# A change to a kernel

A Trainium2 kernel in Tile. Each change is traced through the code before it is run; then its result is given, and at the end why.

## The inputs

From the reference program:

~~~python
D_MODEL = 2048
BATCH = 1
SEQ = 1024
DEPTH = 1
D_MIX = D_MODEL
RWKV_W = D_MIX // 2
HGRN_W = D_MIX - RWKV_W
RWKV_HEAD = 64
RWKV_HEADS = RWKV_W // RWKV_HEAD
HGRN_EXPAND = 128
HGRN_HEADS = HGRN_W // HGRN_EXPAND
HGRN_DV = HGRN_W // HGRN_HEADS
DECAY_LORA = 96
A_LORA = 96
CHUNK = 64
NORM_EPS = 1e-6
LNX_EPS = 64e-5
N_RWKV_COLS = 4 * RWKV_W + DECAY_LORA + A_LORA
N_HGRN_COLS = 4 * HGRN_W
N_IN = N_RWKV_COLS + N_HGRN_COLS
kernel_name = "hymba_rwkv7_hgrn2_layer"
_first_inputs = setup_inputs
_narrow_inputs = setup_inputs
_drawn_inputs = setup_inputs
def setup_inputs(seed: int = 0) -> dict:
    key = jax.random.key(seed)
    ks = jax.random.split(key, 20)
    f32 = jnp.float32
    nrm = lambda k, s, sc: (jax.random.normal(k, s, f32) * sc)
    return {
        "x": nrm(ks[0], (BATCH, SEQ, D_MODEL), 1.0),
        "norm_g": 1.0 + nrm(ks[1], (DEPTH, D_MODEL), 0.02),
        "w_in": nrm(ks[2], (DEPTH, D_MODEL, N_IN), D_MODEL ** -0.5),
        "mu": jax.random.uniform(ks[3], (DEPTH, N_RWKV_COLS), f32, 0.0, 1.0),
        "w0": jax.random.uniform(ks[4], (DEPTH, RWKV_W), f32, -4.0, 0.0),
        "w2": nrm(ks[5], (DEPTH, DECAY_LORA, RWKV_W), 0.1),
        "a0": nrm(ks[6], (DEPTH, RWKV_W), 0.1),
        "a2": nrm(ks[7], (DEPTH, A_LORA, RWKV_W), 0.1),
        "k_k": 0.85 + nrm(ks[8], (DEPTH, RWKV_W), 0.02),
        "k_a": 1.0 + nrm(ks[9], (DEPTH, RWKV_W), 0.02),
        "r_k": nrm(ks[10], (DEPTH, RWKV_HEADS, RWKV_HEAD), 0.1),
        "lnx_w": 1.0 + nrm(ks[11], (DEPTH, RWKV_W), 0.02),
        "lnx_b": nrm(ks[12], (DEPTH, RWKV_W), 0.01),
        "hgrn_norm_g": 1.0 + nrm(ks[13], (DEPTH, HGRN_W), 0.02),
        "lb_param": nrm(ks[14], (DEPTH + 1, HGRN_W), 0.1),
        "w_out": nrm(ks[15], (DEPTH, D_MIX, D_MODEL), D_MIX ** -0.5),
        "final_g": 1.0 + nrm(ks[16], (D_MODEL,), 0.02),
    }
def setup_inputs(seed=0):
    import zlib
    import numpy as np
    out = dict(_first_inputs(seed))
    spreads = {}
    factors = {'a0': 4.554,
     'k_k': 8.0,
     'k_a': 8.0,
     'lnx_w': 8.0,
     'lnx_b': 8.0,
     'hgrn_norm_g': 7.459,
     'final_g': 2.899}
    for name, (base, spread) in spreads.items():
        noise = np.random.default_rng([zlib.crc32(name.encode()), seed]).standard_normal(out[name].shape)
        drawn = base * np.exp(spread * noise) if base else spread * noise
        out[name] = __import__('jax').numpy.asarray(drawn.astype(out[name].dtype))
    for name, factor in factors.items():
        out[name] = (out[name] * factor).astype(out[name].dtype)
    return out
def setup_inputs(seed=0):
    out = dict(_narrow_inputs(seed))
    wider = {'k_k': 11.39,
     'k_a': 3.76,
     'lnx_w': 5.09,
     'lnx_b': 10.34,
     'hgrn_norm_g': 4.25,
     'final_g': 3.26}
    for name, times in wider.items():
        mean = out[name].mean()
        out[name] = (mean + times * (out[name] - mean)).astype(out[name].dtype)
    return out
def setup_inputs(seed=0):
    import zlib
    import numpy as np
    out = dict(_drawn_inputs(seed))
    spreads = {}
    factors = {}
    for name, (base, spread) in spreads.items():
        noise = np.random.default_rng([zlib.crc32(name.encode()), seed]).standard_normal(out[name].shape)
        drawn = base * np.exp(spread * noise) if base else spread * noise
        out[name] = __import__('jax').numpy.asarray(drawn.astype(out[name].dtype))
    for name, factor in factors.items():
        out[name] = (out[name] * factor).astype(out[name].dtype)
    return out
~~~

## The kernel

This version passes the check below.

~~~python
import math
from contextlib import ExitStack
import numpy as np
import concourse.bass as bass
import concourse.tile as tile
from concourse import mybir
F32 = mybir.dt.float32
F32R = mybir.dt.float32r
U8 = mybir.dt.uint8
AF = mybir.ActivationFunctionType
ALU = mybir.AluOpType
AX = mybir.AxisListType
P = 128
T = 1024
D = 2048
W = 1024
HT = 512
NK = D // P
NP = 8
LORA = 96
KS = 8
C0 = math.exp(-0.5)
NORM_EPS = 1e-6
LNX_EPS = 64e-5
R0, K0, V0, G0, WD0, AD0 = 0, W, 2 * W, 3 * W, 4 * W, 4 * W + LORA
HQ0 = 4 * W + 2 * LORA
HF0, HI0, HG0 = HQ0 + W, HQ0 + 2 * W, HQ0 + 3 * W
VMU, VW0, VA0, VKK, VKA, VRK, VLW, VLB, VHN, VLP, VMWD, VMAD, NVEC = (
    0, 32, 40, 48, 56, 64, 72, 80, 88, 96, 112, 113, 114,
)
CID, CBU, CPB, CPK, CBO, CO2, CRS, CIQ, NCST = 0, 128, 256, 512, 768, 896, 898, 1410, 1666
LEVELS = (1, 2, 4, 8, 16, 32)
def shape_constants():
    c = np.zeros((P, NCST), np.float32)
    p = np.arange(P)
    c[:, CID : CID + P] = np.eye(P)
    hs, ss = (p // 32) % 2, 32 * (p // 64) + p % 32
    c[:, CBU : CBU + P] = hs[:, None] == (p // 64)[None, :]
    t = np.arange(64)
    for base, s in ((CPB, ss), (CPK, p % 64)):
        le = s[:, None] <= t[None, :]
        lt = s[:, None] < t[None, :]
        c[:, base : base + 256] = np.concatenate([le, lt, lt, le], axis=1)
    c[:, CBO : CBO + P] = (p // 64)[:, None] == (p // 64)[None, :]
    c[:, CO2 : CO2 + 2] = (p // 64)[:, None] == np.arange(2)[None, :]
    c[:, CRS : CRS + HT] = (np.arange(HT) % 64 != 0)[None, :]
    q = p // 32
    iq = np.arange(8)[None, :, None] + 8 * q[:, None, None] == np.arange(32)[None, None, :]
    c[:, CIQ : CIQ + 256] = iq.reshape(P, 256)
    m = np.zeros((P, P + 64 * len(LEVELS)), np.uint8)
    m[:, :P] = np.eye(P)
    u = np.arange(64)
    for l, b in enumerate(LEVELS):
        lo = 2 * b * (u // b)
        m[:, P + 64 * l : P + 64 * (l + 1)] = (p[:, None] >= lo) & (p[:, None] < lo + b)
    return c, m
class Layer:
    def __init__(self, ctx, tc):
        self.tc, self.nc = tc, tc.nc
        self.cp = ctx.enter_context(tc.tile_pool(name="const", bufs=1))
        self.ps = ctx.enter_context(tc.tile_pool(name="ps", bufs=1, space=bass.MemoryType.PSUM))
        self.dr = ctx.enter_context(tc.tile_pool(name="dr", bufs=1, space=bass.MemoryType.DRAM))
    def constants(self, cst, msk, vecs):
        nc, cp = self.nc, self.cp
        self.cst = cp.tile([P, CIQ], F32, name="cst")
        self.csrc = cst
        self.msk = cp.tile([P, P + 64 * len(LEVELS)], U8, name="msk")
        self.vec = cp.tile([P, NVEC], F32, name="vec")
        nc.sync.dma_start(out=self.vec, in_=vecs)
        nc.sync.dma_start(out=self.cst, in_=cst[:, 0:CIQ])
        nc.sync.dma_start(out=self.msk, in_=msk)
        self.ident = self.cst[:, CID : CID + P]
        self.mhalf = cp.tile([P, 8], F32, name="mhalf")
        nc.vector.memset(self.mhalf, -0.5)
        v = self.vec
        self.omu = cp.tile([P, 34], F32, name="omu")
        nc.vector.tensor_scalar(self.omu[:, 0:32], v[:, VMU : VMU + 32], -1.0, 1.0, op0=ALU.mult, op1=ALU.add)
        nc.vector.tensor_scalar(self.omu[:, 32:34], v[:, VMWD : VMWD + 2], -1.0, 1.0, op0=ALU.mult, op1=ALU.add)
        self.hw0 = cp.tile([P, NP], F32, name="hw0")
        self.ha0 = cp.tile([P, NP], F32, name="ha0")
        self.hka = cp.tile([P, NP], F32, name="hka")
        self.oka = cp.tile([P, NP], F32, name="oka")
        self.hhn = cp.tile([P, NP], F32, name="hhn")
        for dst, off in ((self.hw0, VW0), (self.ha0, VA0), (self.hka, VKA), (self.hhn, VHN)):
            nc.vector.tensor_scalar_mul(dst, v[:, off : off + NP], 0.5)
        nc.vector.tensor_scalar(self.oka, self.hka, -1.0, 1.0, op0=ALU.mult, op1=ALU.add)
        l0, l1 = v[:, VLP : VLP + NP], v[:, VLP + NP : VLP + 2 * NP]
        mx = cp.tile([P, NP], F32, name="lbmx")
        e = cp.tile([P, 2, NP], F32, name="lbe")
        nc.vector.tensor_tensor(mx, l0, l1, op=ALU.max)
        nc.vector.tensor_tensor(e[:, 0, :], l0, mx, op=ALU.subtract)
        nc.vector.tensor_tensor(e[:, 1, :], l1, mx, op=ALU.subtract)
        nc.scalar.activation(e, e, AF.Exp)
        nc.vector.tensor_tensor(mx, e[:, 0, :], e[:, 1, :], op=ALU.add)
        nc.vector.reciprocal(mx, mx)
        lb = cp.tile([P, NP], F32, name="lb")
        nc.vector.tensor_tensor(lb, e[:, 0, :], mx, op=ALU.mult)
        self.fm = cp.tile([P, NP], F32, name="fm")
        self.fc = cp.tile([P, NP], F32, name="fc")
        nc.vector.tensor_scalar(self.fm, lb, -0.5, 0.5, op0=ALU.mult, op1=ALU.add)
        nc.vector.tensor_tensor(self.fc, lb, self.fm, op=ALU.add)
    def scan_state(self, ctx):
        nc = self.nc
        self.sp = ctx.enter_context(self.tc.tile_pool(name="scan", bufs=1))
        sp = self.sp
        self.S = sp.tile([P, NP, P], F32, name="S")
        self.HS = sp.tile([P, NP, P], F32, name="HS")
        self.carry = sp.tile([P, 34], F32, name="carry")
        self.AT = sp.tile([P, 4, P], F32, name="AT")
        self.Ep = sp.tile([P, 8, 65], F32, name="Ep")
        self.Bb = sp.tile([P, 8, P], F32, name="Bb")
        self.Kb = sp.tile([P, 8, P], F32, name="Kb")
        self.Vt = sp.tile([P, 8, P], F32, name="Vt")
        self.TT = sp.tile([P, 8, P], F32, name="TT")
        self.Pb = sp.tile([64, 8, 64], F32, name="Pb")
        self.Xh = sp.tile([64, 8, 64], F32, name="Xh")
        for t in (self.S, self.HS, self.AT, self.Bb, self.Kb, self.Vt, self.TT, self.Pb, self.Xh):
            nc.gpsimd.memset(t, 0.0)
        nc.gpsimd.memset(self.Ep[:, :, 0:1], 1.0)
    def psum(self, tag, bufs):
        return self.ps.tile([P, 512], F32, name=tag, tag=tag, bufs=bufs)
    def pg(self):
        return self.psum("g", 2)
    def pm(self):
        return self.psum("m", 3)
    def pc(self):
        return self.psum("c", 3)
    def tmp(self, name, bufs=1, n=HT, parts=P, tag=None):
        return self.sp.tile([parts, n], F32, name=name, tag=tag or name, bufs=bufs)
    def shifted(self, dst, ps, col, mu, half, rows=P):
        nc = self.nc
        s = self.tmp("shift", 2, HT + 1)
        nc.scalar.activation(s[:rows, 1:], ps[:rows, :], AF.Copy, scale=mu[:rows])
        if half == 0:
            nc.gpsimd.memset(s[:rows, 0:1], 0.0)
            nc.gpsimd.tensor_copy(self.carry[:rows, col : col + 1], s[:rows, HT : HT + 1])
        else:
            nc.gpsimd.tensor_copy(s[:rows, 0:1], self.carry[:rows, col : col + 1])
        nc.vector.scalar_tensor_tensor(
            dst, ps[:rows, :], self.omu[:rows, col : col + 1], s[:rows, 0:HT], op0=ALU.mult, op1=ALU.add
        )
    def rwkv_evac(self, which, i, half, ps):
        nc = self.nc
        mu = self.vec[:, VMU + 8 * which + i : VMU + 8 * which + i + 1]
        t = self.tmp(("r_", "k_", "v_", "g_")[which], (1, 1, 1, 2)[which])
        self.shifted(t, ps, 8 * which + i, mu, half)
        if which == 3:
            th = self.tmp("th", 2)
            nc.scalar.activation(th, t, AF.Tanh, scale=0.5)
            nc.vector.scalar_tensor_tensor(t, th, 1.0, t, op0=ALU.add, op1=ALU.mult)
        return t
    def hgrn_evac(self, which, i, ps):
        nc = self.nc
        if which == 0:
            th = self.tmp("th", 2)
            nc.scalar.activation(th, ps, AF.Tanh, scale=0.5)
            f = self.tmp("hf")
            nc.vector.tensor_scalar(
                f, th, self.fm[:, i : i + 1], self.fc[:, i : i + 1], op0=ALU.mult, op1=ALU.add
            )
            k = self.tmp("hk")
            nc.vector.tensor_scalar(k, f, -1.0, 1.0, op0=ALU.mult, op1=ALU.add)
            return f, k
        if which == 1:
            q = self.sp.tile([P, 4, 192], F32, name="hq", tag="hq")
            nc.scalar.copy(q[:, :, 0:P], ps.rearrange("p (c t) -> p c t", c=4))
            return q
        if which == 2:
            v = self.tmp("hv")
            nc.scalar.copy(v, ps)
            return v
        th = self.tmp("th", 2)
        nc.scalar.activation(th, ps, AF.Tanh, scale=0.5)
        g = self.tmp("hg")
        nc.vector.scalar_tensor_tensor(g, th, 1.0, ps, op0=ALU.add, op1=ALU.mult)
        return g
    def hgrn_scan(self, i, half, f, k, q, v, g, y):
        nc, ident = self.nc, self.ident
        nch = 4
        cs = [slice(c * P, (c + 1) * P) for c in range(nch)]
        pt = self.pm()
        for c in range(nch):
            nc.tensor.transpose(pt[:, cs[c]], v[:, cs[c]], ident)
        vt = self.tmp("hvt")
        nc.scalar.copy(vt, pt)
        qp = self.tmp("hqp")
        nc.vector.tensor_tensor(
            qp.rearrange("p (c t) -> p c t", c=nch), q[:, :, 0:P], f.rearrange("p (c t) -> p c t", c=nch), op=ALU.mult
        )
        nc.scalar.copy(q[:, :, P:192], qp.rearrange("p (c u e) -> p c u e", c=nch, e=2)[:, :, :, 1])
        yield
        yield
        AT = self.AT
        for c0 in (0, 2):
            pl = self.pm()
            plv = pl[:, 0:384].rearrange("p (c n) -> p c n", c=2)
            for c in (0, 1):
                nc.tensor.matmul(plv[:, c, :], lhsT=k[:, cs[c0 + c]], rhs=q[:, c0 + c, :], start=True, stop=True)
            nc.vector.copy_predicated(
                AT[:, c0 : c0 + 2, :], self.msk[:, 0:P].unsqueeze(1).broadcast_to([P, 2, P]), plv[:, :, 0:P]
            )
            nc.vector.copy_predicated(
                AT[:, c0 : c0 + 2, :].rearrange("p c (u e) -> p c u e", e=2)[:, :, :, 1],
                self.msk[:, P : P + 64].unsqueeze(1).broadcast_to([P, 2, 64]),
                plv[:, :, P:192],
            )
            yield
        tot = f
        for l in range(1, 8):
            b = 1 << l
            h = b // 2
            n = HT // b
            tv = tot.rearrange("p (n e) -> p n e", e=2)
            kv = k.rearrange("p (n e j) -> p n e j", e=2, j=h)
            qv = qp.rearrange("p (n e j) -> p n e j", e=2, j=h)
            nc.vector.tensor_tensor(
                kv[:, :, 0, :], kv[:, :, 0, :], tv[:, :, 1:2].broadcast_to([P, n, h]), op=ALU.mult
            )
            nc.vector.tensor_tensor(
                qv[:, :, 1, :], qv[:, :, 1, :], tv[:, :, 0:1].broadcast_to([P, n, h]), op=ALU.mult
            )
            nt = self.sp.tile([P, n], F32, name=f"tot{b}")
            nc.vector.tensor_tensor(nt, tv[:, :, 0], tv[:, :, 1], op=ALU.mult)
            tot = nt
            yield
            yield
            if b == P:
                break
            pl = self.pm()
            rows = P if b < 64 else 64
            for c in range(nch):
                nc.tensor.matmul(
                    pl[:rows, c * 64 : (c + 1) * 64],
                    lhsT=k[:, c * P : c * P + rows],
                    rhs=qp[:, cs[c]].rearrange("p (n e j) -> p n e j", e=2, j=b)[:, :, 1, :],
                    start=True,
                    stop=True,
                )
            if b < 64:
                m = self.msk[:, P + 64 * l : P + 64 * (l + 1)]
                nc.vector.copy_predicated(
                    AT.rearrange("p c (n e j) -> p c n e j", e=2, j=b)[:, :, :, 1, :],
                    m.rearrange("p (n j) -> p n j", j=b).unsqueeze(1).broadcast_to([P, nch, 64 // b, b]),
                    pl[:, 0:256].rearrange("p (c n j) -> p c n j", c=nch, j=b),
                )
            else:
                nc.scalar.copy(AT[0:64, :, 64:P], pl[0:64, 0:256].rearrange("p (c j) -> p c j", c=nch))
            yield
        pk = self.pm()
        for c in range(nch):
            nc.tensor.transpose(pk[:, cs[c]], k[:, cs[c]], ident)
        kt = self.tmp("hkt", tag="hq")
        nc.scalar.copy(kt, pk)
        yield
        yield
        psu = self.pm()
        for c in range(nch):
            nc.tensor.matmul(psu[:, cs[c]], lhsT=kt[:, cs[c]], rhs=vt[:, cs[c]], start=True, stop=True)
        st = self.sp.tile([P, 3, P], F32, name="hst")
        S0 = self.HS[:, i, :]
        s3 = self.sp.tile([P, P], F32, name="hs3")
        states = [S0, st[:, 0, :], st[:, 1, :], st[:, 2, :], s3]
        for c in range(nch):
            nc.vector.scalar_tensor_tensor(
                states[c + 1], states[c], tot[:, c : c + 1], psu[:, cs[c]], op0=ALU.mult, op1=ALU.add
            )
        yield
        yield
        po = self.pm()
        for c in range(nch):
            nc.tensor.matmul(po[:, cs[c]], lhsT=AT[:, c, :], rhs=vt[:, cs[c]], start=True, stop=False)
            nc.tensor.matmul(po[:, cs[c]], lhsT=qp[:, cs[c]], rhs=states[c], start=False, stop=True)
        nc.gpsimd.tensor_copy(S0, s3)
        ss = self.tmp("hss", 1, 8)
        sq = self.tmp("th", 2)
        for c in range(nch):
            nc.scalar.activation(sq[:, cs[c]], po[:, cs[c]], AF.Square, accum_out=ss[:, c : c + 1])
        nc.gpsimd.tensor_scalar(ss[:, 0:nch], ss[:, 0:nch], 1.0 / P, NORM_EPS, op0=ALU.mult, op1=ALU.add)
        nc.gpsimd.tensor_tensor(ss[:, 4 : 4 + nch], ss[:, 0:nch], self.mhalf[:, 0:nch], op=ALU.pow)
        yield
        yield
        yield
        yield
        on = self.tmp("on", tag="hv")
        for c in range(nch):
            nc.scalar.activation(on[:, cs[c]], po[:, cs[c]], AF.Copy, scale=ss[:, 4 + c : 5 + c])
        yield
        yield
        pt = self.pm()
        for c in range(nch):
            nc.tensor.transpose(pt[:, cs[c]], on[:, cs[c]], ident)
        yt = self.tmp("yt", tag="hf")
        nc.vector.scalar_tensor_tensor(yt, pt, self.hhn[:, i : i + 1], g, op0=ALU.mult, op1=ALU.mult)
        nc.sync.dma_start(out=y, in_=yt)
    def rwkv_scan(self, i, half, r, k, v, g, thwd, adm, w2, a2, lsc, xsc, y):
        nc, sp, ident, cst = self.nc, self.sp, self.ident, self.cst
        Ep, Bb, Kb, Vt, TT = self.Ep, self.Bb, self.Kb, self.Vt, self.TT
        col = slice(i * P, (i + 1) * P)
        one = lambda tile_, off=0: tile_[:, off + i : off + i + 1]
        ch = lambda x: x.rearrange("p (c t) -> p c t", t=64)
        wa = sp.tile([LORA, 2, P], F32, name="wa")
        nc.sync.dma_start(out=wa[:, 0, :], in_=w2[:, col])
        nc.sync.dma_start(out=wa[:, 1, :], in_=a2[:, col])
        kk = self.tmp("kk")
        nc.scalar.activation(kk, k, AF.Copy, scale=one(self.vec, VKK))
        ksq = self.tmp("ksq")
        nc.scalar.activation(ksq, kk, AF.Square)
        yield
        yield
        yield
        pz = self.pm()
        nc.tensor.matmul(pz, lhsT=wa[:, 0, :], rhs=thwd, start=True, stop=True)
        thw = self.tmp("th", 2)
        nc.scalar.activation(thw, pz, AF.Tanh, scale=0.5, bias=one(self.hw0))
        nc.vector.tensor_scalar_add(thw, thw, 1.0)
        G = self.tmp("G", tag="km")
        nc.vector.tensor_tensor_scan(G, cst[:, CRS : CRS + HT], thw, initial=0.0, op0=ALU.mult, op1=ALU.add)
        nc.scalar.activation(Ep[:, :, 1:65], ch(G), AF.Exp, scale=-0.5 * C0)
        Em = self.tmp("Em")
        nc.scalar.activation(Em, G, AF.Exp, scale=0.5 * C0)
        yield
        pz = self.pm()
        nc.tensor.matmul(pz, lhsT=wa[:, 1, :], rhs=adm, start=True, stop=True)
        tha = self.tmp("th", 2)
        nc.scalar.activation(tha, pz, AF.Tanh, scale=0.5, bias=one(self.ha0))
        yield
        pn = self.pm()
        for c in range(8):
            nc.tensor.matmul(
                pn[0:64, 2 * c : 2 * c + 2], lhsT=ksq[:, 64 * c : 64 * c + 64], rhs=cst[:, CO2 : CO2 + 2],
                start=True, stop=True,
            )
        D2 = self.tmp("D2", 1, 8)
        for b in (0, 1):
            for h in (0, 1):
                nc.vector.tensor_scalar(
                    D2[64 * b + 32 * h : 64 * b + 32 * h + 32, :],
                    pn[32 * b : 32 * b + 32, h : 16 : 2],
                    1e-24, -2.0, op0=ALU.max, op1=ALU.mult,
                )
        nc.vector.reciprocal(D2, D2)
        yield
        AR = sp.tile([P, 4, 4, 64], F32, name="AR")
        par = lambda x: x.rearrange("p (j e t) -> p j e t", e=2, t=64)
        Ev = Ep.rearrange("p (j e) t -> p j e t", e=2)
        nc.vector.tensor_tensor(AR[:, :, 1:3, :], par(kk), Ev[:, :, :, 0:64], op=ALU.mult)
        yield
        km = self.tmp("km")
        nc.vector.tensor_scalar(km, tha, one(self.hka), one(self.oka), op0=ALU.mult, op1=ALU.add)
        nc.vector.tensor_tensor(km, km, k, op=ALU.mult)
        yield
        ab = k
        nc.vector.scalar_tensor_tensor(ab, tha, 1.0, kk, op0=ALU.add, op1=ALU.mult)
        yield
        for h in (0, 1):
            hp = slice(64 * h, 64 * h + 64)
            nc.vector.tensor_tensor(
                Bb.rearrange("p c (b h t) -> p c b h t", b=2, h=2)[hp, :, :, h, :],
                ab.rearrange("p (c b t) -> p c b t", b=2, t=32)[hp],
                Em.rearrange("p (c b t) -> p c b t", b=2, t=32)[hp],
                op=ALU.mult,
            )
            yield
        nc.vector.tensor_tensor(AR[:, :, 0:4:3, :], par(r), Ev[:, :, :, 1:65], op=ALU.mult)
        yield
        PB = sp.tile([P, 8, P], F32, name="PB")
        PBv = PB.rearrange("p (j e) t -> p j (e t)", e=2)
        for q in (0, 1):
            yield
            pp = self.pm()
            for c in range(4 * q, 4 * q + 4):
                nc.tensor.matmul(
                    pp[:, (c % 4) * P : (c % 4 + 1) * P], lhsT=Bb[:, c, :],
                    rhs=AR[:, c // 2, 2 * (c % 2) : 2 * (c % 2) + 2, :], start=True, stop=True,
                )
            for c in range(4 * q, 4 * q + 4):
                nc.vector.scalar_tensor_tensor(
                    PB[:, c, :], pp[:, (c % 4) * P : (c % 4 + 1) * P], D2[:, c : c + 1],
                    cst[:, CPB + (c % 2) * P : CPB + (c % 2 + 1) * P], op0=ALU.mult, op1=ALU.mult,
                )
        yield
        for b in (0, 1):
            for h in (0, 1):
                rows = slice(64 * b + 32 * h, 64 * b + 32 * h + 32)
                for e in (0, 1):
                    nc.sync.dma_start(
                        out=lsc[b, e::2, h, :, :].rearrange("j s t -> s j t"),
                        in_=PBv[rows, :, 64 + 64 * e + 32 * b : 96 + 64 * e + 32 * b],
                    )
        L = sp.tile([P, 32, 32], F32, name="L")
        for q in range(4):
            nc.sync.dma_start(out=L[32 * q : 32 * q + 32], in_=lsc.rearrange("b c h s t -> (b c h) s t"))
        X = sp.tile([P, 8, 32], F32, name="X")
        nc.sync.dma_start(out=X.rearrange("p j t -> p (j t)"), in_=self.csrc[:, CIQ : CIQ + 256])
        for h in (0, 1):
            hp = slice(64 * h, 64 * h + 64)
            nc.vector.tensor_tensor(Kb[hp, :, 64 * h : 64 * h + 64], ch(km)[hp], ch(Em)[hp], op=ALU.mult)
            yield
        for q in (0, 1):
            pt = self.pm()
            for c in range(4 * q, 4 * q + 4):
                nc.tensor.transpose(pt[0:64, (c % 4) * P : (c % 4 + 1) * P], v[:, 64 * c : 64 * c + 64], ident)
            for h in (0, 1):
                nc.scalar.copy(
                    Vt[64 * h : 64 * h + 64, 4 * q : 4 * q + 4, 64 * h : 64 * h + 64],
                    pt[0:64, :].rearrange("p (c h n) -> p c h n", c=4, h=2)[:, :, h, :],
                )
            yield
        PK = sp.tile([P, 8, P], F32, name="PK")
        for q in (0, 1):
            pp = self.pm()
            for c in range(4 * q, 4 * q + 4):
                nc.tensor.matmul(
                    pp[:, (c % 4) * P : (c % 4 + 1) * P], lhsT=Kb[:, c, :],
                    rhs=AR[:, c // 2, 2 * (c % 2) : 2 * (c % 2) + 2, :], start=True, stop=True,
                )
            nc.vector.tensor_tensor(
                PK[:, 4 * q : 4 * q + 4, :].rearrange("p (j e) t -> p j (e t)", e=2),
                pp.rearrange("p (j x) -> p j x", j=2),
                cst[:, CPK : CPK + 256].unsqueeze(1).broadcast_to([P, 2, 256]),
                op=ALU.mult,
            )
            yield
        rk = self.tmp("ksq")
        nc.vector.scalar_tensor_tensor(rk, km, one(self.vec, VRK), r, op0=ALU.mult, op1=ALU.mult)
        for h in (0, 1):
            for e in (0, 1):
                nc.scalar.copy(
                    self.Pb[32 * h : 32 * h + 32, e::2, 32 * h : 32 * h + 32],
                    PBv[32 * h : 32 * h + 32, :, 96 + 64 * e : 128 + 64 * e],
                )
        yield
        yield
        pb = self.pm()
        nc.tensor.matmul(pb, lhsT=cst[:, CBO : CBO + P], rhs=rk, start=True, stop=True)
        bv = self.tmp("bv", tag="Em")
        nc.vector.tensor_tensor(bv, pb, v, op=ALU.mult)
        nc.scalar.activation(bv, bv, AF.Identity, bias=one(self.vec, VLB))
        yield
        Kt = sp.tile([P, 8, P], F32, name="Kt")
        for q in (0, 1):
            pt = self.pm()
            for c in range(4 * q, 4 * q + 4):
                nc.tensor.transpose(pt[:, (c % 4) * P : (c % 4 + 1) * P], Kb[:, c, :], ident)
            nc.scalar.copy(Kt[:, 4 * q : 4 * q + 4, :], pt.rearrange("p (c n) -> p c n", c=4))
            yield
        nc.gpsimd.memset(L.rearrange("p s t -> p (s t)")[:, 0:1024:33], 1.0)
        for t in range(1, 32):
            w = sp.tile([P, 8, 32], F32, name="Xw")
            nc.vector.tensor_tensor(
                w[:, :, 0 : t + 1], X[:, :, 0 : t + 1],
                L[:, 0 : t + 1, t].unsqueeze(1).broadcast_to([P, 8, t + 1]), op=ALU.mult,
            )
            nc.vector.tensor_reduce(X[:, :, t : t + 1], w[:, :, 0 : t + 1], axis=AX.X, op=ALU.add)
            if t % SUB == SUB - 1:
                yield
        for q in range(4):
            nc.sync.dma_start(
                out=xsc.rearrange("b c h s t -> (b c h) s t")[:, 8 * q : 8 * q + 8, :], in_=X[32 * q : 32 * q + 32]
            )
        Xl = sp.tile([64, 8, 32], F32, name="Xl", tag="X")
        for h in (0, 1):
            nc.sync.dma_start(out=Xl[32 * h : 32 * h + 32], in_=xsc[0, :, h].rearrange("c s t -> s c t"))
            nc.sync.dma_start(
                out=self.Xh[32 * h : 32 * h + 32, :, 32 * h : 32 * h + 32],
                in_=xsc[1, :, h].rearrange("c s t -> s c t"),
            )
        for b in (0, 1):
            for e in (0, 1):
                ab0 = 64 * (1 - e) + 32 * b
                for h in (0, 1):
                    nc.sync.dma_start(
                        out=TT[ab0 : ab0 + 32, e::2, 64 * b + 32 * h : 64 * b + 32 * h + 32],
                        in_=xsc[b, e::2, h].rearrange("c s t -> s c t"),
                    )
        Bt = sp.tile([P, 8, P], F32, name="Bt", tag="L")
        for q in (0, 1):
            pt = self.pm()
            for c in range(4 * q, 4 * q + 4):
                nc.tensor.transpose(pt[:, (c % 4) * P : (c % 4 + 1) * P], Bb[:, c, :], ident)
            for c in range(4 * q, 4 * q + 4):
                nc.scalar.activation(
                    Bt[:, c, :], pt[:, (c % 4) * P : (c % 4 + 1) * P], AF.Copy, scale=D2[:, c : c + 1]
                )
            yield
            yield
        for _ in range(XWAIT):
            yield
        Xt = sp.tile([64, 8, 32], F32, name="Xt", tag="Xw")
        nc.vector.transpose(Xt.rearrange("p c t -> p (c t)"), Xl.rearrange("p c t -> p (c t)"))
        yield
        yield
        p1 = self.pm()
        for c in range(8):
            nc.tensor.matmul(
                p1[0:64, 32 * c : 32 * c + 32], lhsT=self.Pb[:, c, :], rhs=Xt[:, c, :], start=True, stop=True
            )
        Y1 = sp.tile([64, 8, 32], F32, name="Y1", tag="X")
        nc.scalar.copy(Y1, p1[0:64, 0:256].rearrange("p (c t) -> p c t", c=8))
        yield
        yield
        p2 = self.pm()
        for c in range(8):
            nc.tensor.matmul(
                p2[0:32, 64 * c : 64 * c + 64], lhsT=Y1[:, c, :], rhs=self.Xh[:, c, :], start=True, stop=True
            )
        for e in (0, 1):
            nc.scalar.copy(
                TT[64 * (1 - e) : 64 * (1 - e) + 32, e::2, 64:P],
                p2[0:32, :].rearrange("p (j e t) -> p j e t", e=2, t=64)[:, :, e, :],
            )
        yield
        Y = sp.tile([P, 4, P], F32, name="Y", tag="kk")
        S = self.S[:, i, :]
        for c in range(8):
            e = c % 2
            yr = slice(64 * e, 64 * e + 64)
            wc = Ep[:, c, 64:65]
            ps = self.pc()
            nc.tensor.matmul(ps[:, 0:P], lhsT=PK[:, c, :], rhs=Vt[:, c, :], start=True, stop=False)
            nc.tensor.matmul(ps[:, 0:P], lhsT=AR[:, c // 2, 2 * e : 2 * e + 2, :], rhs=S, start=False, stop=True)
            R = sp.tile([P, P], F32, name="R", bufs=2)
            nc.vector.tensor_copy(R, ps[:, 0:P])
            SW = sp.tile([P, P], F32, name="SW", bufs=2)
            nc.scalar.activation(SW, S, AF.Copy, scale=wc)
            yield
            pu = self.pc()
            nc.tensor.matmul(pu[:, 0:P], lhsT=TT[:, c, :], rhs=R, start=True, stop=True)
            U = sp.tile([P, P], F32, name="U", bufs=2)
            nc.vector.tensor_tensor(U, pu[:, 0:P], cst[:, CBU : CBU + P], op=ALU.mult)
            pq = self.pc()
            nc.tensor.matmul(pq[:, 0:P], lhsT=Kt[:, c, :], rhs=Vt[:, c, :], start=True, stop=False)
            yield
            nc.tensor.matmul(pq[:, 0:P], lhsT=Bt[:, c, :], rhs=U, start=False, stop=True)
            nc.vector.scalar_tensor_tensor(S, pq[:, 0:P], wc, SW, op0=ALU.mult, op1=ALU.add)
            nc.tensor.matmul(ps[:, P : 2 * P], lhsT=PB[:, c, :], rhs=U, start=True, stop=True)
            nc.vector.tensor_tensor(Y[yr, c // 2, :], ps[yr, P : 2 * P], R[yr, :], op=ALU.add)
            yield
        Yg = Y.rearrange("p j (h n) -> p (j h) n", h=2)
        st = self.sp.tile([P, 3, 8], F32, name="gn")
        nc.vector.tensor_reduce(st[:, 0, :].unsqueeze(2), Yg, axis=AX.X, op=ALU.add)
        nc.gpsimd.tensor_scalar_mul(st[:, 0, :], st[:, 0, :], 1.0 / 64)
        yield
        yield
        nc.vector.tensor_tensor(Yg, Yg, st[:, 0, :].unsqueeze(2).broadcast_to([P, 8, 64]), op=ALU.subtract)
        sq = self.tmp("th", 2)
        nc.scalar.activation(sq, Y.rearrange("p j n -> p (j n)"), AF.Square)
        yield
        yield
        nc.vector.tensor_reduce(st[:, 1, :].unsqueeze(2), sq.rearrange("p (g n) -> p g n", n=64), axis=AX.X, op=ALU.add)
        nc.gpsimd.tensor_scalar(st[:, 1, :], st[:, 1, :], 1.0 / 64, LNX_EPS, op0=ALU.mult, op1=ALU.add)
        nc.gpsimd.tensor_tensor(st[:, 2, :], st[:, 1, :], self.mhalf, op=ALU.pow)
        yield
        yield
        yield
        nc.vector.tensor_tensor(Yg, Yg, st[:, 2, :].unsqueeze(2).broadcast_to([P, 8, 64]), op=ALU.mult)
        yield
        yield
        pt = self.pm()
        for j in range(4):
            nc.tensor.transpose(pt[:, j * P : (j + 1) * P], Y[:, j, :], ident)
        yt = self.tmp("yt", tag="r_")
        nc.vector.scalar_tensor_tensor(yt, pt, one(self.vec, VLW), bv, op0=ALU.mult, op1=ALU.add)
        nc.vector.scalar_tensor_tensor(yt, yt, 0.5, g, op0=ALU.mult, op1=ALU.mult)
        nc.sync.dma_start(out=y, in_=yt)
    def split(self, hi, lo, src):
        nc = self.nc
        nc.scalar.copy(hi, src)
        nc.vector.tensor_tensor(lo, src, hi.bitcast(F32), op=ALU.subtract)
    def weights(self, blocks):
        self.blocks, self.block, self.edge = blocks, 0, 0
        self.raws, self.parts = [], []
    def feed(self, part):
        nc, wp = self.nc, self.wp
        per, end = NK // KH, len(self.blocks) * (NK // KH)
        ahead = min(part + DAHEAD, max(part, self.edge) + SAHEAD - 1, end)
        while len(self.raws) * (KS // KH) < ahead:
            w, col, n = self.blocks[len(self.raws) // (NK // KS)]
            kb = len(self.raws) % (NK // KS)
            raw = wp.tile([P, KS, P], F32, name="raw", bufs=RAWB)
            nc.sync.dma_start(
                out=raw[:, :, 0:n],
                in_=w[kb * KS * P : (kb + 1) * KS * P, col : col + n].rearrange("(k p) c -> p k c", p=P),
            )
            self.raws.append(raw)
        while len(self.parts) < min(part + SAHEAD, end):
            m = len(self.parts)
            n = self.blocks[m // per][2]
            raw = self.raws[m // (KS // KH)]
            k0 = (m % (KS // KH)) * KH
            hi = wp.tile([P, KH, P], F32R, name="whi", bufs=WB)
            lo = wp.tile([P, KH, P], F32R, name="wlo", bufs=WB)
            self.split(hi[:, :, 0:n], lo[:, :, 0:n], raw[:, k0 : k0 + KH, 0:n])
            self.parts.append((hi, lo))
    def gemm(self, xs, evac):
        nc = self.nc
        n = self.blocks[self.block][2]
        ps = self.pg()
        for m in range(NK // KH):
            part = self.block * (NK // KH) + m
            self.feed(part)
            hi, lo = self.parts[part]
            for k in range(KH):
                kk = m * KH + k
                x = xs[kk]
                nc.tensor.matmul(ps[0:n, :], lhsT=hi[:, k, 0:n], rhs=x[:, 0, :], start=kk == 0, stop=False)
                nc.tensor.matmul(ps[0:n, :], lhsT=hi[:, k, 0:n], rhs=x[:, 1, :], start=False, stop=False)
                nc.tensor.matmul(ps[0:n, :], lhsT=lo[:, k, 0:n], rhs=x[:, 0, :], start=False, stop=kk == NK - 1)
                if kk == EVAC and self.evac:
                    self.evac()
                    self.evac = None
                self.step()
        self.block += 1
        if self.evac:
            self.evac()
        self.evac = lambda: evac(ps)
    def step(self):
        for s in list(self.scans):
            if next(s, self) is self:
                self.scans.remove(s)
    def rstd(self, ss, n, count):
        nc = self.nc
        nc.gpsimd.tensor_scalar(ss, ss, 1.0 / count, NORM_EPS, op0=ALU.mult, op1=ALU.add)
        nc.gpsimd.tensor_tensor(ss, ss, self.mhalf[:, 0:n], op=ALU.pow)
    def x_slots(self):
        return [self.xp.tile([P, 2, HT], F32R, name="xs", tag="xs", bufs=NK) for _ in range(NK)]
    def prep(self, x, ng, half):
        nc, wp = self.nc, self.wp
        xv = x[half * HT : (half + 1) * HT, :].rearrange("(a p) d -> p a d", p=P)
        ss = self.cp.tile([P, 2, 4], F32, name="xss", bufs=2)
        for a in range(4):
            for b in range(2):
                xr = wp.tile([P, KS * P], F32, name="raw", tag="raw", bufs=RAWB)
                nc.sync.dma_start(out=xr, in_=xv[:, a, b * KS * P : (b + 1) * KS * P])
                nc.scalar.activation(xr, xr, AF.Square, accum_out=ss[:, b, a : a + 1])
                self.step()
        rs = self.cp.tile([P, 4], F32, name="xrs", bufs=2)
        nc.gpsimd.tensor_tensor(rs, ss[:, 0, :], ss[:, 1, :], op=ALU.add)
        self.rstd(rs, 4, D)
        xs = self.x_slots()
        for k2 in range(NK // 2):
            xr = wp.tile([P, 4, 2 * P], F32, name="raw", tag="raw", bufs=RAWB)
            nc.sync.dma_start(out=xr, in_=xv[:, :, k2 * 2 * P : (k2 + 1) * 2 * P])
            nc.vector.tensor_tensor(xr, xr, rs.unsqueeze(2).broadcast_to([P, 4, 2 * P]), op=ALU.mult)
            for j in range(2):
                k = 2 * k2 + j
                pt = self.pm()
                for a in range(4):
                    nc.tensor.transpose(pt[:, a * P : (a + 1) * P], xr[:, a, j * P : (j + 1) * P], self.ident)
                g = ng[:, k : k + 1]
                nc.scalar.activation(xs[k][:, 0, :], pt, AF.Copy, scale=g)
                nc.vector.scalar_tensor_tensor(
                    xs[k][:, 1, :], pt, g, xs[k][:, 0, :].bitcast(F32), op0=ALU.mult, op1=ALU.subtract
                )
                self.step()
        return xs
    def mixed(self, ysc, half):
        nc, wp = self.nc, self.wp
        xs = self.x_slots()
        for k2 in range(NK // 2):
            yr = wp.tile([P, 2, HT], F32, name="raw", tag="raw", bufs=RAWB)
            nc.sync.dma_start(
                out=yr, in_=ysc[2 * k2 : 2 * k2 + 2, :, half * HT : (half + 1) * HT].rearrange("k p t -> p k t")
            )
            for j in range(2):
                self.split(xs[2 * k2 + j][:, 0, :], xs[2 * k2 + j][:, 1, :], yr[:, j, :])
        return xs
    def out_evac(self, op, h, ss, fg, j, ps):
        nc = self.nc
        ot = op.tile([P, HT], F32, name="ot", bufs=2)
        nc.scalar.copy(ot, ps)
        def rest():
            yield
            yield
            pt = self.pm()
            for a in range(4):
                nc.tensor.transpose(pt[:, a * P : (a + 1) * P], ot[:, a * P : (a + 1) * P], self.ident)
            hv = h[:, :, j * P : (j + 1) * P]
            nc.vector.tensor_tensor(hv, hv, pt.rearrange("p (a c) -> p a c", a=4), op=ALU.add)
            if j % 4 == 3:
                yield
                for a in range(4):
                    sq = op.tile([P, HT], F32, name="sq", bufs=2)
                    hc = h[:, a, (j - 3) * P : (j + 1) * P]
                    nc.scalar.activation(sq, hc, AF.Square, accum_out=ss[:, j // 4, a : a + 1])
                    nc.vector.tensor_tensor(hc, hc, fg[:, (j - 3) * P : (j + 1) * P], op=ALU.mult)
                    yield
        self.scans.append(rest())
    def out_proj(self, op, x, xs, fg, out, half):
        nc = self.nc
        rows = slice(half * HT, (half + 1) * HT)
        h = op.tile([P, 4, D], F32, name="h")
        nc.sync.dma_start(out=h, in_=x[rows, :].rearrange("(a p) d -> p a d", p=P))
        ss = op.tile([P, 4, 4], F32, name="hss")
        for j in range(NK):
            self.gemm(xs, lambda ps, j=j: self.out_evac(op, h, ss, fg, j, ps))
        def finish():
            rs = op.tile([P, 4], F32, name="hrs")
            nc.vector.tensor_reduce(rs.unsqueeze(2), ss.rearrange("p j a -> p a j"), axis=AX.X, op=ALU.add)
            self.rstd(rs, 4, D)
            yield
            for a in range(4):
                if a % 2:
                    nc.scalar.activation(h[:, a, :], h[:, a, :], AF.Copy, scale=rs[:, a : a + 1])
                else:
                    nc.vector.tensor_scalar_mul(h[:, a, :], h[:, a, :], rs[:, a : a + 1])
                nc.sync.dma_start(out=out[rows, :][a * P : (a + 1) * P, :], in_=h[:, a, :])
                yield
        self.after = finish()
RAWB = 3
WB = 4
KH = 4
DAHEAD = 8
SAHEAD = 4
EVAC = 1
SUB = 3
XWAIT = 4
def layer_kernel(tc, x, w_in, w2, a2, w_out, final_g, ng, vecs, cst, msk, out):
    nc = tc.nc
    with ExitStack() as ctx:
        ctx.enter_context(tc.manual_schedule())
        L = Layer(ctx, tc)
        L.xp = ctx.enter_context(tc.tile_pool(name="xs", bufs=1))
        L.wp = ctx.enter_context(tc.tile_pool(name="w", bufs=1))
        L.scans, L.evac = [], None
        ngt = L.cp.tile([P, NK], F32, name="ngt")
        nc.sync.dma_start(out=ngt, in_=ng)
        L.constants(cst, msk, vecs)
        ysc = L.dr.tile([NK, P, T], F32, name="ysc")
        half_blocks = [(w_in, WD0, LORA), (w_in, AD0, LORA)]
        for i in range(NP):
            half_blocks += [(w_in, o + i * P, P) for o in (K0, R0, V0, G0, HF0, HQ0, HI0, HG0)]
        L.weights(2 * half_blocks + 2 * [(w_out, j * P, P) for j in range(NK)])
        with ExitStack() as sctx:
            L.scan_state(sctx)
            for half in (0, 1):
                xs = L.prep(x, ngt, half)
                L.edge = (half + 1) * len(half_blocks) * (NK // KH)
                cols = slice(half * HT, (half + 1) * HT)
                lora = {}
                def wd(ps):
                    lora["w"] = L.tmp("thwd", 1, HT, LORA)
                    L.shifted(lora["w"], ps, 32, L.vec[:, VMWD : VMWD + 1], half, LORA)
                    nc.scalar.activation(lora["w"], lora["w"], AF.Tanh)
                def ad(ps):
                    lora["a"] = L.tmp("adm", 1, HT, LORA)
                    L.shifted(lora["a"], ps, 33, L.vec[:, VMAD : VMAD + 1], half, LORA)
                L.gemm(xs, wd)
                L.gemm(xs, ad)
                for i in range(NP):
                    got = {}
                    def rwkv(ps, which, i=i, got=got):
                        got[which] = L.rwkv_evac(which, i, half, ps)
                        if which == 3:
                            lsc = L.dr.tile([2, 8, 2, 32, 32], F32, name="lsc", bufs=2)
                            xsc = L.dr.tile([2, 8, 2, 32, 32], F32, name="xsc", bufs=2)
                            L.scans.append(
                                L.rwkv_scan(
                                    i, half, got[0], got[1], got[2], got[3], lora["w"], lora["a"],
                                    w2, a2, lsc, xsc, ysc[i, :, cols],
                                )
                            )
                    for which in (1, 0, 2, 3):
                        L.gemm(xs, lambda ps, which=which, rwkv=rwkv: rwkv(ps, which))
                    hgot = {}
                    def hgrn(ps, which, i=i, got=hgot):
                        got[which] = L.hgrn_evac(which, i, ps)
                        if which == 3:
                            L.scans.append(
                                L.hgrn_scan(i, half, *got[0], got[1], got[2], got[3], ysc[NP + i, :, cols])
                            )
                    for which in (0, 1, 2, 3):
                        L.gemm(xs, lambda ps, which=which, hgrn=hgrn: hgrn(ps, which))
                L.evac()
                L.evac = None
            xs = L.mixed(ysc, 0)
            L.edge += NK * (NK // KH)
            while L.scans:
                L.step()
        with tc.tile_pool(name="op", bufs=1) as op:
            fg = op.tile([P, D], F32, name="fg")
            nc.sync.dma_start(out=fg, in_=final_g.partition_broadcast(P))
            for half in (0, 1):
                if half:
                    xs = L.mixed(ysc, half)
                    L.edge += NK * (NK // KH)
                L.out_proj(op, x, xs, fg, out, half)
                L.evac()
                L.evac = None
                while L.scans:
                    L.step()
                for _ in L.after:
                    pass
def pack(blocks):
    cols = []
    for b in blocks:
        b = np.asarray(b).reshape(-1)
        if b.size == LORA:
            b = np.concatenate([b, np.zeros(P - LORA, b.dtype)])
        cols.append(b.reshape(-1, P).T)
    return np.ascontiguousarray(np.concatenate(cols, axis=1))
def kernel(x, norm_g, w_in, mu, w0, w2, a0, a2, k_k, k_a, r_k, lnx_w, lnx_b, hgrn_norm_g, lb_param, w_out, final_g):
    import concourse.bacc as bacc
    from concourse.bass_utils import run_bass_kernel_spmd
    mu = np.asarray(mu).reshape(-1)
    vecs = pack(
        [mu[: 4 * W], w0, a0, k_k, k_a, r_k, lnx_w, lnx_b, hgrn_norm_g, lb_param, mu[4 * W : 4 * W + LORA], mu[4 * W + LORA :]]
    )
    cst, msk = shape_constants()
    ins = {
        "x": np.asarray(x).reshape(T, D),
        "w_in": np.asarray(w_in).reshape(D, -1),
        "w2": np.asarray(w2).reshape(LORA, W),
        "a2": np.asarray(a2).reshape(LORA, W),
        "w_out": np.asarray(w_out).reshape(D, D),
        "final_g": np.asarray(final_g),
        "ng": pack([norm_g]),
        "vecs": vecs,
        "cst": cst,
        "msk": msk,
    }
    ins = {n: np.ascontiguousarray(a) for n, a in ins.items()}
    nc = bacc.Bacc("TRN2", target_bir_lowering=False, num_devices=1)
    aps = [nc.dram_tensor(f"in_{n}", a.shape, mybir.dt.from_np(a.dtype), kind="ExternalInput").ap() for n, a in ins.items()]
    aps.append(nc.dram_tensor("out", (T, D), F32, kind="ExternalOutput").ap())
    with tile.TileContext(nc) as tc:
        layer_kernel(tc, *aps)
    r = run_bass_kernel_spmd(nc, [{f"in_{n}": a for n, a in ins.items()}], core_ids=[0])
    return r.results[0]["out"].reshape(1, T, D)
~~~

## The check

Each version is built for the chip and then run in the instruction-level simulator with its race detector on. The run must end, and the outputs must be finite and agree with the reference within bounds. A version can fail by a data race, a semaphore race, a deadlock, NaN or inf, wrong values, a read of memory that it has not written, or a refusal by the build. The simulator fills memory that was never written with NaN and refuses most reads of bytes that still belong to an earlier tile. Tile gives a tile its slot at its first write; tiles of one tag take their slots in the order in which the code first writes them, while other ready work may be reordered; a deadlock over slots is found when the kernel is built.

## Change 1, to the kernel above

~~~diff
--- before.py
+++ after.py
@@ -559,7 +559,7 @@
         pt = self.pm()
         for j in range(4):
             nc.tensor.transpose(pt[:, j * P : (j + 1) * P], Y[:, j, :], ident)
-        yt = self.tmp("yt", tag="r_")
+        yt = self.tmp("yt", tag="ksq")
         nc.vector.scalar_tensor_tensor(yt, pt, one(self.vec, VLW), bv, op0=ALU.mult, op1=ALU.add)
         nc.vector.scalar_tensor_tensor(yt, yt, 0.5, g, op0=ALU.mult, op1=ALU.mult)
         nc.sync.dma_start(out=y, in_=yt)
@@ -615,9 +615,14 @@
             self.evac()
         self.evac = lambda: evac(ps)
     def step(self):
-        for s in list(self.scans):
-            if next(s, self) is self:
-                self.scans.remove(s)
+        for lane in list(self.scans):
+            todo = self.scans[lane]
+            if next(todo[0], self) is self:
+                todo.pop(0)
+                if not todo:
+                    del self.scans[lane]
+    def queue(self, lane, scan):
+        self.scans.setdefault(lane, []).append(scan)
     def rstd(self, ss, n, count):
         nc = self.nc
         nc.gpsimd.tensor_scalar(ss, ss, 1.0 / count, NORM_EPS, op0=ALU.mult, op1=ALU.add)
@@ -685,7 +690,7 @@
                     nc.scalar.activation(sq, hc, AF.Square, accum_out=ss[:, j // 4, a : a + 1])
                     nc.vector.tensor_tensor(hc, hc, fg[:, (j - 3) * P : (j + 1) * P], op=ALU.mult)
                     yield
-        self.scans.append(rest())
+        self.queue("out", rest())
     def out_proj(self, op, x, xs, fg, out, half):
         nc = self.nc
         rows = slice(half * HT, (half + 1) * HT)
@@ -713,8 +718,8 @@
 DAHEAD = 8
 SAHEAD = 4
 EVAC = 1
-SUB = 3
-XWAIT = 4
+SUB = 2
+XWAIT = 14
 def layer_kernel(tc, x, w_in, w2, a2, w_out, final_g, ng, vecs, cst, msk, out):
     nc = tc.nc
     with ExitStack() as ctx:
@@ -722,7 +727,7 @@
         L = Layer(ctx, tc)
         L.xp = ctx.enter_context(tc.tile_pool(name="xs", bufs=1))
         L.wp = ctx.enter_context(tc.tile_pool(name="w", bufs=1))
-        L.scans, L.evac = [], None
+        L.scans, L.evac = {}, None
         ngt = L.cp.tile([P, NK], F32, name="ngt")
         nc.sync.dma_start(out=ngt, in_=ng)
         L.constants(cst, msk, vecs)
@@ -754,11 +759,12 @@
                         if which == 3:
                             lsc = L.dr.tile([2, 8, 2, 32, 32], F32, name="lsc", bufs=2)
                             xsc = L.dr.tile([2, 8, 2, 32, 32], F32, name="xsc", bufs=2)
-                            L.scans.append(
+                            L.queue(
+                                "rwkv",
                                 L.rwkv_scan(
                                     i, half, got[0], got[1], got[2], got[3], lora["w"], lora["a"],
                                     w2, a2, lsc, xsc, ysc[i, :, cols],
-                                )
+                                ),
                             )
                     for which in (1, 0, 2, 3):
                         L.gemm(xs, lambda ps, which=which, rwkv=rwkv: rwkv(ps, which))
@@ -766,8 +772,9 @@
                     def hgrn(ps, which, i=i, got=hgot):
                         got[which] = L.hgrn_evac(which, i, ps)
                         if which == 3:
-                            L.scans.append(
-                                L.hgrn_scan(i, half, *got[0], got[1], got[2], got[3], ysc[NP + i, :, cols])
+                            L.queue(
+                                "hgrn",
+                                L.hgrn_scan(i, half, *got[0], got[1], got[2], got[3], ysc[NP + i, :, cols]),
                             )
                     for which in (0, 1, 2, 3):
                         L.gemm(xs, lambda ps, which=which, hgrn=hgrn: hgrn(ps, which))
~~~

### Trace

1. The diff, hunk by hunk.
- `yt` in `rwkv_scan` moves from tag `r_` to tag `ksq` (both SBUF, [128, 512] F32, bufs 1).
- `step` walks a dict of lanes and advances only the head generator of each; `queue` is new.
- `rest()` in `out_evac` goes to lane "out".
- `SUB` goes 3 → 2 and `XWAIT` 4 → 14, so the scan has more yields.
- `L.scans` becomes `{}`.
- The rwkv and hgrn scans go to lanes "rwkv" and "hgrn". No shape, operand, DMA pattern or arithmetic changes.

2. Container use. `list(self.scans)` snapshots the keys, so `del self.scans[lane]` is legal inside the loop. `todo` is never empty when kept, so `todo[0]` exists. Both `while L.scans` loops work on a dict, and `setdefault` recreates a deleted lane. All three former `append` sites on `scans` are converted. During the first `prep` the dict is empty and `step` does nothing. `queue` is only called from evac lambdas, never inside a `step`.

3. Length of the rwkv scan in yields, new values.
- Start 3, after Em 4, tha 5, D2 6, AR 7, km 8, ab 9, Bb 11, second AR 12, PB loop 14, before the lsc DMAs 15.
- Kb 17, Vt 19, PK 21, rk/Pb 23, bv 24, Kt 26.
- The solve yields at t = 1, 3, ..., 31: 16, giving 42 (SUB 3 gave t = 2, 5, ..., 29: 10).
- Bt 46, XWAIT 60, Xt 62, Y1 64, p2 65, chunks 8 × 3 = 89, norm 91, 93, 96, 98.
- The tail with `yt` therefore runs at step 98 (formerly 82).

4. Does the lane fall behind? One pair i has 8 gemms of 16 steps, 128 in all. The scan is queued at kk = 1 in block HF, by G's evac, and its first segment runs there; call that s = 0. It ends at s = 98, and the next is queued at s = 128. The queue holds one scan at a time, so serial lanes never delay a start.

5. Are the input tiles read before their slots are retaken? Under `manual_schedule`, a read of an older tile written after the first write, on the same engine, of a new tile that needs its slot would be a cycle.
- `k_`: the next write is K's evac in block R at kk = 1, s = 80. Last uses are km at 7, ab at 8, Bb at 9 and 10.
- `r_`: next write s = 96. Last read is `rk` at 21.
- `v_`: next write s = 112. Last read is `bv` at 23.
- `g_`: two buffers; read at 98, the same slot is retaken only at s = 256.

None of the four is retaken early.

6. Why the tag of `yt` matters: at 98 it comes after r(i+1) was written at 96, and that tile is read until 128 + 21. Under tag `r_` it would wait on a reader issued behind it. Under `ksq` the order is `ksq` (0, last read at 5), `rk` (21, read by the `pb` matmul at 23), `yt` (98, read by the store). The next `ksq` write comes at 128. Nobody else uses that tag, and the size is equal, so the chain runs forward.

7. Other single-slot tags in the lane. Em is last read at 16, and `bv` takes the slot at 23 and lives to 98; the next Em is at 131. `kk` is last read at 8 and Y takes it at 65. X, Xl and Y1 are in order, as are Xw then Xt. Bt takes `L`'s slot after t = 31, the last read of L, and the added yield at t = 31 only lengthens that gap. Bt is needed to about 88, before the next L at 143. `lora["w"]` and `lora["a"]` are read by steps 3 and 4.

8. The shared `th` tag with two slots: can a live tile be asked to yield its slot? `tha` is live 4 to 8, and no evac or hgrn segment writes `th` there. The norm's `sq` is written at 91 and read at 93. The hgrn scan is queued at K kk = 1, s = 64; its yields count 2, 4, then 18 for l = 1..6 → 22, 24, 26, 28, so its `sq` is written at its step 28, s = 92. This lands exactly between. It is one tile beside one live tile, both slots are used, and no third `th` comes before the read at 93 (the next is G's evac at 128). A near miss that closes by count.

9. PSUM tag `m`, three banks. The only tile held over yields is hgrn's `po`, s = 92 to 96. The rwkv scan asks for no `pm` from 65 to 97; its `pt` comes at 98, as does hgrn's final `pt`. The chunk loop uses `c` tiles in unchanged order within one lane.

10. The half boundary. Block HG ends at s = 62; `L.evac()` queues hgrn, and `prep` gives 8 + 16 = 24 steps, s = 63 to 86. Here rwkv is in p2 and the chunks, and hgrn goes through its tree; each `pm` is consumed in its own segment. Then wd's gemm covers 87 to 102. Hgrn's `sq` and rwkv's `sq` both fall at 91: rwkv first, then hgrn, two tiles for two slots, rwkv's read at 93. `po` is held 91 to 95 with no other `pm`. Wd's evac, rewriting `thwd`, comes at 104, after its readers. Half 1's first K evac is at 136, later than 98.

11. Outputs. `L.mixed(ysc, 0)` is issued after half 1's gemms; every half 0 store was issued by about s = 98 of the last pair. The drain then finishes half 1's last scans before `mixed(ysc, 1)`. In that drain the lanes carry the same offsets, and no new evac writes their inputs.

12. Lane "out". `rest()` takes 3 steps, or 8 when j % 4 == 3, and gemms queue one every 16 steps, so a queue never forms. The last one drains before `L.after` reads `ss` and `h`.

13. Dependencies of persistent tiles such as `S`, Ep, Bb, Kb, TT, Pb and Xh: all rwkv accesses stay in one generator at a time, with scan i done 29 steps before scan i+1. Values are untouched, since yields only move segments between matmuls. SBUF does not grow.

14. Weighing. The riskiest new access is `yt` in the `ksq` slot at step 98, closed by `rk`'s last reader at 23 and the next `ksq` at 128. Second is the `th` meeting at 91 to 93, which fits two slots exactly. No fault was found, so the forecast is that it passes.

Verdict before the run: it passes the check (chance of passing: 93 in 100).

### Result

The version passed the check.

## Why change 1 passed

A near version deadlocked:

~~~text
DeadlockException: Deadlock detected!
Tile yt_1810 (needed by I-1811, InstTensorScalarPtr from kernel.py::563) is waiting for a slot of tag 'r_' of pool 'scan' (bufs=1); all of that tag's slots are held by r__1787.
If the tiles on a line above must be live at the same time, raise bufs= for their tag or give some of them another tag.
  line 826, in kernel: with tile.TileContext(nc) as tc:
~~~

From that version to this one (the hunks that bear on the fault; 5 others are left out):

~~~diff
--- before.py
+++ after.py
@@ -560,5 +560,5 @@
         for j in range(4):
             nc.tensor.transpose(pt[:, j * P : (j + 1) * P], Y[:, j, :], ident)
-        yt = self.tmp("yt", tag="r_")
+        yt = self.tmp("yt", tag="ksq")
         nc.vector.scalar_tensor_tensor(yt, pt, one(self.vec, VLW), bv, op0=ALU.mult, op1=ALU.add)
         nc.vector.scalar_tensor_tensor(yt, yt, 0.5, g, op0=ALU.mult, op1=ALU.mult)
~~~

The riskiest spot is the slot of the final `yt`. With `SUB = 2` and `XWAIT = 14` the rwkv scan reaches its tail at step 98 from its own start, where the first kernel reached it at 82. The evac of the next pair's R block writes the next `r_` at step 96. That tile is last read, by `rk`, at 128 + 21.

The near version still has `tag="r_"` on `yt`. Its message says `yt_1810` waits for a slot of tag `r_` while `r__1787` holds the only one. By the count above, `r__1787` is likely the next pair's tile. Its last reader is written after `yt`, so the slot cannot come free first. The first kernel used the same tag safely because 82 comes before 96.

`self.tmp("yt", tag="ksq")` removes the wait. `rk`, the slot's previous tile, is last read by the `pb` matmul at 23, and the next scan writes `ksq` at 128.

The rule, that tiles of one tag take slots in the order of first writes, is in the statement of the check; `bufs=1` is in the message. The lanes change nothing here: a scan ends at 98 and its successor starts at 128, so each lane holds one generator. By this count the hunk that retags `yt` is enough. This split of the two edits is not run.

On a chip. No chip run of this version is shown, and a pass in the simulator leaves that open.

The trace in hindsight. Step 6 decided it: it put the `r_` write at 96, `yt` at 98 and the late reader at 128 + 21, which is the near version's deadlock. Steps 3, 4 and 5 carry the counts behind it, and they recount correctly.

Step 7 is false in "Y takes it at 65". `Y` is created there, but its first write is in the third segment of chunk 0, at 67. `kk` was last read at 8, so the conclusion stands.

The pass settles the doubts on the `th` meeting at 91 to 93 and on `po` held across yields, as far as the build and the simulator go. No step rested on left-out lines.

To carry over. When yields are added to a generator interleaved with other code under a manual schedule, recount the step of each late tile that reuses an input's single-slot tag against the step at which the next round first writes that tag.
